# A change to a kernel

A Trainium2 kernel in raw Bass for eight cores. Each change is traced through the code before it is run; then its result is given, and at the end why.

## The inputs

From the reference program:

~~~python
D_MODEL = 1024
BATCH = 2
SEQ = 8192
DEPTH = 2
EPS = 1e-6
NEG_INF = -1e30
CHUNK = 128
A_GROUPS = 4
A_WIDTH = D_MODEL
A_GROUP_DIM = A_WIDTH // A_GROUPS
B_WIDTH = D_MODEL
POOL_WINDOWS = (2, 4, 8, 16)
B_GROUPS = len(POOL_WINDOWS)
B_GROUP_DIM = B_WIDTH // B_GROUPS
MIX0_IN = 3 * A_WIDTH + 2 * B_WIDTH
MIX0_OUT = A_WIDTH + B_WIDTH
N_HEADS = 16
N_KV_HEADS = 4
HEAD_DIM = 64
GQA_GROUP = N_HEADS // N_KV_HEADS
C_WIDTH = N_HEADS * HEAD_DIM
KV_WIDTH = N_KV_HEADS * HEAD_DIM
MIX1_IN = 2 * C_WIDTH + 2 * KV_WIDTH
WINDOW = 128
ATTN_BLOCK = 128
ROPE_THETA = 500000.0
ROT_DIM = HEAD_DIM // 4
kernel_name = "hybrid_gmlp_pool_swa_encoder"
def setup_inputs(seed: int = 0) -> dict:
    key = jax.random.key(seed)
    ks = jax.random.split(key, 16)
    f32 = jnp.float32
    nrm = lambda k, shp, sc: jax.random.normal(k, shp, f32) * sc
    return {
        "x": nrm(ks[0], (BATCH, SEQ, D_MODEL), 1.0),
        "norm_0": 1.0 + nrm(ks[1], (D_MODEL,), 0.05),
        "w_in_0": nrm(ks[2], (D_MODEL, MIX0_IN), D_MODEL ** -0.5),
        "a_v_norm_0": 1.0 + nrm(ks[3], (A_WIDTH,), 0.05),
        "a_spatial_w_0": nrm(ks[4], (A_GROUPS, CHUNK, CHUNK), CHUNK ** -0.5),
        "a_spatial_b_0": 1.0 + nrm(ks[5], (A_GROUPS, CHUNK), 0.1),
        "b_group_w_0": nrm(ks[6], (B_GROUPS, B_GROUP_DIM, B_GROUP_DIM), B_GROUP_DIM ** -0.5),
        "b_scale_0": 1.0 + nrm(ks[7], (B_WIDTH,), 0.05),
        "w_out_0": nrm(ks[8], (MIX0_OUT, D_MODEL), MIX0_OUT ** -0.5),
        "norm_1": 1.0 + nrm(ks[9], (D_MODEL,), 0.05),
        "w_in_1": nrm(ks[10], (D_MODEL, MIX1_IN), D_MODEL ** -0.5),
        "sink_1": nrm(ks[11], (N_HEADS,), 0.5),
        "w_out_1": nrm(ks[12], (C_WIDTH, D_MODEL), C_WIDTH ** -0.5),
        "final_norm": 1.0 + nrm(ks[13], (D_MODEL,), 0.05),
    }
~~~

## The kernel

This version passes the check below. Parts that the changes do not touch are left out, as marked.

~~~python
import numpy as np
import concourse.bass as bass
import concourse.mybir as mybir
from concourse.bass_utils import run_bass_kernel_spmd
from concourse.alu_op_type import AluOpType as ALU
AF = mybir.ActivationFunctionType
F32 = mybir.dt.float32
BF16 = mybir.dt.bfloat16
SBUF_LO = 16512
SBUF_HI = 229344
D = 1024
S_LEN = 8192
NTK = 2304
NTILE = 18
EPS = 1e-6
N_CORES = 8
POOLW = (2, 4, 8, 16)
class Sched:
    def __init__(self, nc):
        self.nc = nc
        self.names = ['pe', 'act', 'dve', 'pool', 'sp']
        self.prog = {e: [] for e in self.names}
        self.cnt = {e: 0 for e in self.names}
        self.sems = {}
        self.known = {e: {} for e in self.names}
        self.lastw = {}
        self.readers = {}
        self.dcount = {}
        self.dkeys = {}
        self.nwaits = 0
    def sem(self, sk):
        if sk not in self.sems:
            self.sems[sk] = self.nc.alloc_semaphore(name=sk.replace(':', '_'))
        return self.sems[sk]
    def _waits(self, eng, reads, writes):
        deps = {}
        def add(sk, v, raw):
            if sk == 'E:' + eng and eng == 'pe':
                return
            if deps.get(sk, 0) < v:
                deps[sk] = v
# ... lines 42 to 60 left out
        return waits
    def _record(self, me, reads, writes):
        for k in reads:
            self.readers.setdefault(k, {})[me[0]] = me[1]
        for k in writes:
            self.lastw[k] = me
            self.readers[k] = {}
    def op(self, eng, fn, reads=(), writes=(), signal=True):
        waits = self._waits(eng, reads, writes)
        sk = 'E:' + eng
        self.sem(sk)
        if signal:
            self.cnt[eng] += 1
            me = (sk, self.cnt[eng])
        else:
            me = (sk, self.cnt[eng] + 1)
        self.prog[eng].append((waits, fn, me if signal else None))
        self._record(me, reads, writes)
    def dma(self, queue, out, in_, reads=(), writes=(), sem=None):
        waits = self._waits(queue, reads, writes)
        sk = 'D:' + sem
        self.sem(sk)
        self.dcount[sk] = self.dcount.get(sk, 0) + 16
        me = (sk, self.dcount[sk])
        self.prog[queue].append((waits, lambda e: e.dma_start(out=out, in_=in_), me))
        self._record(me, reads, writes)
        ks = self.dkeys.setdefault(sk, set())
        ks.update(writes)
        for k in ks:
            if k in self.lastw and self.lastw[k][0] == sk:
                self.lastw[k] = me
    def dma_t(self, out, in_, reads, writes, sem):
        waits = self._waits('sp', reads, writes)
        sk = 'D:' + sem
        self.sem(sk)
        self.dcount[sk] = self.dcount.get(sk, 0) + 16
        me = (sk, self.dcount[sk])
        self.prog['sp'].append((waits, lambda e: e.dma_start_transpose(out=out, in_=in_), me))
        self._record(me, reads, writes)
    def alias(self, new, old):
        m = {}
        for k in old:
            if k in self.lastw:
                sk, v = self.lastw[k]
                m[sk] = max(m.get(sk, 0), v)
            for sk, v in self.readers.get(k, {}).items():
                m[sk] = max(m.get(sk, 0), v)
        for k in new:
            r = self.readers.setdefault(k, {})
            for sk, v in m.items():
                r[sk] = max(r.get(sk, 0), v)
    def wait_all(self, eng, keys):
        waits = self._waits(eng, keys, ())
        self.prog[eng].append((waits, None, None))
    def emit(self, block):
        deco = {'pe': block.tensor, 'act': block.scalar, 'dve': block.vector,
                'pool': block.gpsimd, 'sp': block.sync}
        for e in self.names:
            prog = self.prog[e]
            def body(eng, prog=prog):
                for waits, fn, me in prog:
                    for sk, v in waits:
                        eng.wait_ge(self.sems[sk], v)
                    if fn is not None:
                        inst = fn(eng)
                        if me is not None:
                            inst.then_inc(self.sems[me[0]], 16 if me[0][0] == 'D' else 1)
            deco[e](body)
    def mm(self, out, lhsT, rhs, start, stop, reads, writes, signal=None):
        if signal is None:
            signal = stop
        self.op('pe', lambda e: e.matmul(out, lhsT, rhs, start=start, stop=stop), reads, writes, signal)
    def act(self, out, in_, func, reads, writes, **kw):
        self.op('act', lambda e: e.activation(out=out, in_=in_, func=func, **kw), reads, writes)
    def copy(self, eng, out, in_, reads, writes):
        if eng == 'act':
            self.op('act', lambda e: e.activation(out=out, in_=in_, func=AF.Copy), reads, writes)
        else:
            self.op(eng, lambda e: e.tensor_copy(out=out, in_=in_), reads, writes)
    def tt(self, eng, out, in0, in1, op, reads, writes):
        self.op(eng, lambda e: e.tensor_tensor(out=out, in0=in0, in1=in1, op=op), reads, writes)
    def ts(self, eng, out, in0, s1, s2, op0, op1, reads, writes):
        if op1 is None:
            self.op(eng, lambda e: e.tensor_scalar(out=out, in0=in0, scalar1=s1, scalar2=None, op0=op0),
                    reads, writes)
        else:
            self.op(eng, lambda e: e.tensor_scalar(out=out, in0=in0, scalar1=s1, scalar2=s2, op0=op0, op1=op1),
                    reads, writes)
    def stt(self, out, in0, scalar, in1, op0, op1, reads, writes):
        self.op('dve', lambda e: e.scalar_tensor_tensor(out=out, in0=in0, scalar=scalar, in1=in1,
                                                        op0=op0, op1=op1), reads, writes)
class Region:
    def __init__(self, nc, base, size):
        self.nc, self.base, self.size, self.off = nc, base, size, 0
    def at(self, name, shape, dtype):
        esz = 4 if dtype == F32 else 2
        n = int(np.prod(shape[1:])) * esz
        n = (n + 63) // 64 * 64
        assert self.off + n <= self.size, f"{name}: {self.off + n - self.size} bytes over"
        t = self.nc.alloc_sbuf_tensor_at(name, list(shape), dtype, offset=self.base + self.off)
        self.off += n
        return t
def build():
    nc = bass.Bass("TRN2", target_bir_lowering=False)
    S = Sched(nc)
    def din(name, shape):
        return nc.dram_tensor(name, list(shape), F32, kind="ExternalInput").ap()
# ... lines 168 to 180 left out
    d_gf = din("gf_bc", [128, D])
    d_ident = din("ident", [128, 128])
    d_wsT = din("wsT", [128, 4, 128])
    d_bbc = din("b_bc", [128, 4, 128])
    d_gv = din("gv_col", [128, 8])
    d_bsc = din("bsc_col", [128, 8])
    d_edge = din("edge", [128, 4, 16])
    d_mk = din("masks", [128, 3, 2, 128])
    d_cos = din("cos", [128, NTILE, 16])
    d_sin = din("sin", [128, NTILE, 16])
    d_sink = din("sink_bc", [128, 16])
    out = nc.dram_tensor("out", [16 * 128, D], F32, kind="ExternalOutput").ap()
# ... lines 193 to 195 left out
    sizes[0] = ('C', SBUF_HI - SBUF_LO - total)
    base, at = {}, SBUF_LO
    for name, n in sizes:
        base[name] = (at, n)
        at += n
    def region(name, skip=0, size=None):
        b, n = base[name]
        return Region(nc, b + skip, (n if size is None else skip + size) - skip)
    C = region('C')
    IDF = C.at("IDF", [128, 128], F32)
    ONES = C.at("ONES", [128, 128], F32)
    MHALF = C.at("MHALF", [128, 4], F32)
    ST = C.at("ST", [128, 64], F32)
    R4 = [C.at(f"R4_{i}", [128, 4], F32) for i in range(2)]
    JUNK = C.at("JUNK", [128, D], BF16)
    G0C = C.at("G0C", [128, 8], F32)
    GV = C.at("GV", [128, 8], F32)
    BSC = C.at("BSC", [128, 8], F32)
    EDGE = C.at("EDGE", [128, 4, 16], F32)
    ESK = C.at("ESK", [128, 16], F32)
    DEN = C.at("DEN", [128, 16], F32)
    PS = nc.alloc_psum_tensor("ps", [128, 8, 512], F32)
    PB = [PS[:, i, :] for i in range(8)]
    rr = {'pb': 0, 'st': 0, 'n': 8}
    def next_pb():
        i = rr['pb'] % rr['n']
        rr['pb'] += 1
        return PB[i], f'pb{i}'
    def new_stat():
        i = rr['st']
        rr['st'] += 1
        assert i < 64
        return ST[:, i:i + 1], f'st{i}'
    def rstd_from_sumsq(st, stk):
        S.ts('pool', st, st, 1.0 / D, EPS, ALU.mult, ALU.add, [stk], [stk])
        S.tt('pool', st, st, MHALF[:, 0:1], ALU.pow, [stk, 'mhalf'], [stk])
    def norm_stats(x_ap, xkey):
        st, stk = new_stat()
        S.act(JUNK[:], x_ap, AF.Square, [xkey], ['junk', stk], accum_out=st)
        rstd_from_sumsq(st, stk)
        return st, stk
    GRP = [(0, 272, 256), (256, 512, 512), (768, 512, 512), (1280, 512, 512), (1792, 512, 512)]
    TIL = [(0, t * 128) if t < 2 else (1 + (t - 2) // 4, (t - 2) % 4 * 128) for t in range(NTILE)]
    rh = region('H')
    HT = [rh.at(f"HT{j}", [128, 8, n], BF16) for j, (_, n, _) in enumerate(GRP)]
    rv = region('V')
    XS = [rv.at(f"XS{i}", [128, 8, 512], F32) for i in range(2)]
    X0 = region('V').at("X0", [128, 8, 272], F32)
    VB = region('V').at("VB", [128, NTILE, D], BF16)
    rya = region('YA')
    XS.append(rya.at("XS2", [128, 8, 512], F32))
    SQ = [rya.at(f"SQ{i}", [128, 512], F32) for i in range(4)]
    SA = [rya.at(f"SA{i}", [128, 512], F32) for i in range(2)]
    SB = rya.at("SB", [128, 512], F32)
    DG = rya.at("DG", [128, 512], F32)
    rya = region('YA')
    XB = [rya.at(f"XB{i}", [128, 2320], F32) for i in range(2)]
    TA = rya.at("TA", [128, 2320], F32)
    TB = rya.at("TB", [128, 2320], F32)
    rya, ryb = region('YA'), region('YB')
    YA = [rya.at(f"YA{j}", [128, 8, n], BF16) for j, (_, _, n) in enumerate(GRP)]
    YB = [ryb.at(f"YB{j}", [128, 8, n], BF16) for j, (_, _, n) in enumerate(GRP)]
    rw = region('WA')
    WBG = [rw.at(f"WBG{c}", [128, 8, 128], BF16) for c in range(8)]
    rw = region('WA')
    WV = [rw.at(f"WV{n}", [128, 8, 512], BF16) for n in range(2)]
    WXT = region('WB').at("WXT", [128, 8, 1024], BF16)
    rw = region('WB')
    WUG = [rw.at(f"WUG{i}", [128, 2, 8, 128], BF16) for i in range(3)]
    M1 = [rw.at(f"M1_{i}", [128, 512], F32) for i in range(2)]
    WP = region('WC').at("WP", [128, 8, 1024], BF16)
    WG = region('WG').at("WG", [128, 4, 2, 256], BF16)
    TG = [None, None]
# ... lines 269 to 272 left out
    UC = [rg.at(f"UC{i}", [128, 512], F32) for i in range(2)]
    WO0 = [region('WA').at("WO0A", [128, 8, 1024], BF16), region('WC').at("WO0B", [128, 8, 1024], BF16)]
    WST = C.at("WST", [128, 4, 128], BF16)
    RAK = C.at("RAK", [128, 4, 16], F32)
    BBCat = C.base + C.off
    BBC = C.at("BBC", [128, 4, 128], F32)
    X1 = Region(nc, base['H'][0], base['H'][1] + base['V'][1]).at("X1", [128, NTILE, D], F32)
    def xs(j):
        return XS[j % 3] if j else X0
    def xkey(j, h):
        return f'xs{j % 3}_{h}' if j else f'x0_{h}'
    def load_x(j, after=None):
        if after:
            S.wait_all('sp', [after])
        for h in range(4):
            src = d_xa[j - 1, :, 2 * h:2 * h + 2, :] if j else d_xb[:, 2 * h:2 * h + 2, :]
            S.dma('sp', xs(j)[:, 2 * h:2 * h + 2, :], src, writes=[xkey(j, h)], sem=xkey(j, h))
    def load_wbg(c):
        S.dma('pool', WBG[c][:], d_wbg[c], writes=[f'wbg{c}'], sem=f'wbg{c}')
# ... lines 292 to 297 left out
    for i in range(2):
        S.op('dve', lambda e, i=i: e.memset(R4[i][:], 1.0), writes=[f'r4_{i}'])
    S.wait_all('pool', ['x0_1'])
    for c in range(4):
        load_wbg(c)
# ... lines 303 to 305 left out
        _, n, _ = GRP[j]
# ... lines 307 to 323 left out
    def blocks(n):
        return [(b, min(128, n - 128 * b)) for b in range((n + 127) // 128)]
    def n_col(j):
        _, n, _ = GRP[j]
        sa, sak = SA[j % 2], f'sa{j % 2}'
        r4, r4k = R4[j % 2], f'r4_{j % 2}'
        pc, pck = next_pb()
        for b, m in blocks(n):
            S.mm(pc[0:m, b:b + 1], sa[:, 128 * b:128 * b + m], ONES[:, 0:1], True, True, [sak, 'ones'], [pck],
                 signal=(128 * b + m == n))
        full = n // 128
        S.ts('dve', r4[:, 0:full], pc[:, 0:full], 1.0 / D, EPS, ALU.mult, ALU.add, [pck], [r4k])
        if n % 128:
            m = n % 128
            S.ts('dve', r4[0:m, full:full + 1], pc[0:m, full:full + 1], 1.0 / D, EPS, ALU.mult, ALU.add, [pck], [r4k])
        nb = len(blocks(n))
        S.tt('pool', r4[:, 0:nb], r4[:, 0:nb], MHALF[:, 0:nb], ALU.pow, [r4k, 'mhalf'], [r4k])
        full = n // 128
        S.tt('dve', DG[:, 0:full * 128].rearrange("p (b q) -> p b q", b=full),
             IDF[:].unsqueeze(1).broadcast_to([128, full, 128]),
             r4[:, 0:full].unsqueeze(2).broadcast_to([128, full, 128]), ALU.mult, ['idf', r4k], ['dg'])
        if n % 128:
            m = n % 128
            S.ts('dve', DG[:, full * 128:n], IDF[:, 0:m], r4[:, full:full + 1], None, ALU.mult, None,
                 ['idf', r4k], ['dg'])
    def n_bc(j):
        _, n, _ = GRP[j]
        pr, prk = next_pb()
        S.mm(pr[:, 0:n], ONES[:], DG[:, 0:n], True, True, ['ones', 'dg'], [prk])
        nrm_pr[j] = (pr, prk)
    def n_h(j, kc):
        off, n, _ = GRP[j]
        pr, prk = nrm_pr[j]
        S.stt(HT[j][:, kc, :], xs(j)[:, kc, :], G0C[:, kc:kc + 1], pr[:, 0:n], ALU.mult, ALU.mult,
              [xkey(j, kc // 2), 'g0', prk], [f'ht{j}_{kc}'])
    def gate(j, c):
        off, _, n = GRP[j]
        pg, pgk = next_pb()
        for kc in range(8):
            S.mm(pg[:, 0:n], WBG[c][:, kc, :], HT[j][:, kc, 0:n], kc == 0, kc == 7,
                 [f'ht{j}_{kc}', f'wbg{c}'], [pgk])
        return lambda: S.act(YB[j][:, c, :], pg[:, 0:n], AF.Silu, [pgk], [f'yb{j}_{c}'])
    def fold(m):
        for gp in range(2):
            pw, pwk = next_pb()
            for gi in range(2):
                g = 2 * gp + gi
                for h in range(2):
                    S.mm(pw[:, gi * 256:gi * 256 + 256], WXT[:, 2 * g + h, m * 128:(m + 1) * 128], WG[:, g, h, :],
                         h == 0, h == 1, [f'wxt{g}', 'wg'], [pwk], signal=(gi == 1 and h == 1))
            S.copy('act' if gp else 'dve', WP[:, m, gp * 512:gp * 512 + 512], pw[:, :], [pwk], [f'wp{m}_{gp}'])
    def load_wv(i):
        S.alias([f'wv{i}'], [f'wbg{2 * i}', f'wbg{2 * i + 1}'])
        n, h = i // 2, i % 2
        S.dma('pool', WV[n][:, 4 * h:4 * h + 4, :], d_wv[n, :, 4 * h:4 * h + 4, :], writes=[f'wv{i}'], sem=f'wv{i}')
    def hs(j, *kcs):
        return [lambda kc=kc: n_h(j, kc) for kc in kcs]
    def sqs(j, *kcs):
        return [lambda kc=kc: n_sq(j, kc) for kc in kcs]
    plan = {}
    def put(j, c, *fns):
        plan.setdefault((j, c), []).extend(fns)
    for c in range(4):
        put(0, c, *sqs(1, 2 * c, 2 * c + 1))
    put(0, 3, lambda: n_col(1))
    put(0, 5, lambda: n_bc(1), *hs(1, *range(8)))
    for c, kcs in enumerate(((0, 1, 2), (3, 4, 5), (6, 7))):
        put(1, c, *sqs(2, *kcs))
    put(1, 3, lambda: n_col(2))
    put(1, 5, lambda: n_bc(2), *hs(2, *range(8)))
    for j in (3, 4):
        for i, (a, b) in enumerate(((j - 2, 6), (j - 2, 7), (j - 1, 0), (j - 1, 1))):
            put(a, b, *sqs(j, 2 * i, 2 * i + 1))
        put(j - 1, 3, lambda j=j: n_col(j))
        put(j - 1, 5, lambda j=j: n_bc(j), *hs(j, *range(8)))
    for m in range(8):
        put(4, m, lambda m=m: fold(m))
    for m in range(4):
        put(4, 2 * m + 1, lambda m=m: load_wv(m))
    for kc in range(8):
        n_sq(0, kc)
    n_col(0)
    n_bc(0)
    for kc in range(8):
        n_h(0, kc)
    S.wait_all('pool', ['xs1_1'])
    for c in range(4, 8):
        load_wbg(c)
    load_x(2, 'wbg5')
    S.alias([f'xs0_{h}' for h in range(4)], [f'x0_{h}' for h in range(4)])
    load_x(3, 'xs2_1')
    for j in range(5):
        for c in range(8):
# ... lines 417 to 420 left out
            if (j, c) == (0, 7):
                load_x(4, 'xs0_1')
                S.dma('sp', BSC[:], d_bsc[:, :], writes=['bsc'], sem='c_bsc')
                S.dma('sp', EDGE[:], d_edge[:, :, :], writes=['edge'], sem='c_edge')
                S.dma('sp', BBC[:], d_bbc[:, :, :], writes=['bbc'], sem='c_bbc')
                S.dma('sp', GV[:], d_gv[:, :], writes=['gv'], sem='c_gv')
                S.dma('sp', ESK[:], d_sink[:, :], writes=['esk'], sem='c_esk')
            if (j, c) == (2, 3):
                S.wait_all('pool', ['xs1_1'])
                S.dma('pool', WG[:], d_wg[:, :, :, :], writes=['wg'], sem='c_wg')
                for h in range(4):
                    S.dma('pool', WXT[:, 2 * h:2 * h + 2, :], d_wxt[h], writes=[f'wxt{h}'], sem=f'wxt{h}')
                S.dma('pool', WST[:], d_wsT[:, :, :], writes=['wst'], sem='c_wst')
    for g, w in enumerate(POOLW):
        S.ts('dve', BSC[:, 2 * g:2 * g + 2], BSC[:, 2 * g:2 * g + 2], 1.0 / w, None, ALU.mult, None, ['bsc'], ['bsc'])
    def load_ug(c):
        S.dma('pool', WUG[c % 3][:], d_wug[c], writes=[f'wug{c % 3}'], sem=f'wug{c % 3}')
# ... lines 438 to 444 left out
        for j, (off, n, _) in enumerate(GRP):
# ... lines 446 to 455 left out
    def pooling(c, xi):
# ... lines 457 to 459 left out
        N = NTK + 16
# ... lines 461 to 477 left out
        for j, (off, _, n) in enumerate(GRP):
            S.stt(YB[j][:, c, :], dst[:, 8 + off:8 + off + n], BSC[:, c:c + 1], YB[j][:, c, :], ALU.mult, ALU.mult,
                  [dk, 'bsc', f'yb{j}_{c}'], [f'yb{j}_{c}'])
    def v_tile(t):
        j, off = TIL[t]
        for nb in range(2):
            pv, pvk = next_pb()
            for kc in range(8):
                S.mm(pv[:, :], HT[j][:, kc, off:off + 128], WV[nb][:, kc, :], kc == 0, kc == 7,
                     [f'ht{j}_{kc}', f'wv{2 * nb + kc // 4}'], [pvk])
            S.act(VB[:, t, nb * 512:(nb + 1) * 512], pv[:, :], AF.Gelu_apprx_tanh, [pvk], [f'vb{t}'])
        st, stk = norm_stats(VB[:, t, :], f'vb{t}')
        return lambda: S.act(VB[:, t, :], VB[:, t, :], AF.Copy, [f'vb{t}', stk], [f'vb{t}'], scale=st)
# ... lines 491 to 503 left out
        for _ in range(quota[i]):
# ... lines 505 to 513 left out
    def load_wo0(i):
        S.dma('pool', WO0[i // 4][:, 2 * (i % 4):2 * (i % 4) + 2, :], d_wo0[i], writes=[f'wo0_{i}'], sem=f'wo0_{i}')
    it = 0
    for c in range(8):
        hd = c // 2
        wug, wk = WUG[c % 3], f'wug{c % 3}'
        for j, (off, _, n) in enumerate(GRP):
# ... lines 521 to 533 left out
            for t in range(nt):
                T = off // 128 + t
                S.mm(ps[:, t * 128:(t + 1) * 128], VB[:, T, c * 128:(c + 1) * 128], WST[:, hd, :], True, True,
                     [f'vb{T}', 'wst'], [psk], signal=(t == nt - 1))
            S.stt(M1[i][:, 0:n].rearrange("p (t i) -> p t i", t=nt), ps[:, 0:n].rearrange("p (t i) -> p t i", t=nt),
                  GV[:, c:c + 1], BBC[:, hd:hd + 1, :].broadcast_to([128, nt, 128]), ALU.mult, ALU.add,
                  [psk, 'gv', 'bbc'], [f'm1_{i}'])
            S.tt('pool', M1[i][:, 0:n], M1[i][:, 0:n], UC[i][:, 0:n], ALU.mult, [f'm1_{i}', f'uc{i}'], [f'm1_{i}'])
            S.stt(YA[j][:, c, :], M1[i][:, 0:n], 0.5, TG[i][:, 0:n], ALU.mult, ALU.mult, [f'm1_{i}', f'tg{i}'],
                  [f'ya{j}_{c}'])
        if c + 3 < 8:
            load_ug(c + 3)
# ... lines 546 to 549 left out
    at = 0
    for j, (_, n, _) in enumerate(GRP):
        spans.append((at, at + 16 * n, [f'ht{j}_{kc}' for kc in range(8)]))
        at += 16 * n
# ... lines 554 to 556 left out
    for T in range(1, NTILE + 1):
        lo, hi = 4096 * (T - 1), 4096 * T
        S.alias([f'x1_{T}'], [k for a, z, ks in spans if a < hi and z > lo for k in ks])
    def load_x1(T):
        S.dma('sp', X1[:, T - 1, :], d_x[(T - 1) * 128:T * 128, :], writes=[f'x1_{T}'], sem=f'x1_{T % 6}')
    for T in range(1, 9):
        load_x1(T)
    def grp_keys(nm, j):
        return [f'{nm}{j}_{c}' for c in range(8)]
    def blk(nm, j):
        return base[nm][0] + (4096 + 8192 * (j - 1) if j else 0)
    W1 = {}
    W1N = ['kv', 'q0', 'q1', 'g0', 'g1']
    W1at = {'kv': base['WB'][0], 'q0': base['WB'][0] + 8192, 'q1': blk('YA', 1), 'g0': blk('YB', 1),
            'g1': blk('YA', 2), 'o0': blk('YB', 2), 'o1': blk('YA', 4)}
    for nm, b in W1at.items():
        W1[nm] = nc.alloc_sbuf_tensor_at(f"W1{nm}", [128, 8, 512], BF16, offset=b)
    def load_w1(nm, old):
        S.alias([f'w1{nm}'], old)
        src = d_w1[W1N.index(nm)] if nm in W1N else d_wo1[int(nm[1])]
        for h in range(2):
            S.dma('pool', W1[nm][:, 4 * h:4 * h + 4, :], src[:, 4 * h:4 * h + 4, :], writes=[f'w1{nm}'], sem=f'w1{nm}')
    r = region('WG')
    G1 = r.at("G1", [128, D], F32)
    r = region('L')
    COS = r.at("COS", [128, NTILE, 16], F32)
    SIN = r.at("SIN", [128, NTILE, 16], F32)
    MK = r.at("MK", [128, 3, 2, 128], BF16)
    r = Region(nc, blk('YB', 3), 8192)
    HB1 = r.at("HB1", [128, D], BF16)
    HT1 = [r.at(f"HT1_{i}", [128, 8, 128], BF16) for i in range(3)]
    RAQ = Region(nc, base['C'][0], 1024).at("RAQ", [128, 16, 16], F32)
    r = Region(nc, blk('YA', 3), 8192)
    QKB = r.at("QKB", [128, 20, 64], BF16)
    RB = r.at("RB", [128, 20, 16], F32)
    KT = [r.at(f"KT{i}", [128, 2, 128], BF16) for i in range(4)]
    VV = [r.at(f"VV{i}", [128, 4, 66], BF16) for i in range(4)]
    r = Region(nc, blk('YA', 0), 4096)
    YB1 = r.at("YB1", [128, D], BF16)
    YT = r.at("YT", [128, 8, 128], BF16)
    r = Region(nc, blk('YB', 0), 4096)
    HT1.append(r.at("HT1_3", [128, 8, 128], BF16))
    QT = [r.at("QT0", [128, 8, 128], BF16), None]
    r = Region(nc, blk('YB', 4), 8192 + 16384)
    QT[1] = r.at("QT1", [128, 8, 128], BF16)
    GF = r.at("GF", [128, D], F32)
    OB = [r.at("OB0", [128, D], F32), None]
    SG = [r.at(f"SG{i}", [128, D], BF16) for i in range(2)]
    TGB = [r.at("TGB0", [128, 512], F32), None]
    ORAW = r.at("ORAW", [128, 16, 65], F32)
    TGB[1] = Region(nc, BBCat, 2048).at("TGB1", [128, 512], F32)
    r = region('WC')
    PTG = [r.at(f"PTG{i}", [128, 2, 3, 512], BF16) for i in range(2)]
    OB[1] = r.at("OB1", [128, D], F32)
    S.alias(['g1'], ['uc0', 'uc1'])
    S.dma('sp', G1[:], d_g1[:, :], writes=['g1'], sem='c_g1')
    S.alias(['cos', 'sin', 'mk'], ['tg0', 'tg1'])
    S.dma('sp', COS[:], d_cos[:, :, :], writes=['cos'], sem='c_cos')
    S.dma('sp', SIN[:], d_sin[:, :, :], writes=['sin'], sem='c_sin')
    S.dma('pool', MK[:], d_mk[:, :, :, :], writes=['mk'], sem='c_mk')
    for T in range(9, NTILE + 1):
        load_x1(T)
    wb_keys = ['wug0', 'wug1', 'wug2', 'm1_0', 'm1_1']
    def out0_tile(T):
        t = T - 1
        j, o = TIL[t]
        cs = slice(o, o + 128)
        for nb in range(2):
            po, pok = next_pb()
            for k in range(16):
                y, yk = (YA[j], f'ya{j}_{k}') if k < 8 else (YB[j], f'yb{j}_{k - 8}')
                S.mm(po[:, :], y[:, k % 8, cs], WO0[k // 8][:, k % 8, nb * 512:(nb + 1) * 512], k == 0, k == 15,
                     [yk, f'wo0_{k // 2}'], [pok])
            S.tt('dve', X1[:, t, nb * 512:(nb + 1) * 512], po[:, :], X1[:, t, nb * 512:(nb + 1) * 512], ALU.add,
                 [pok, f'x1_{T}'], [f'x1_{T}'])
    def load_late(T):
        if T == 2:
            load_w1('kv', wb_keys)
            S.alias(['y1_0', 'y1_1', 'yt'], grp_keys('ya', 0))
            S.alias(['ht13', 'qt0'], grp_keys('yb', 0))
        elif T == 4:
            load_w1('q0', wb_keys)
        elif T == 6:
            load_w1('q1', grp_keys('ya', 1))
            load_w1('g0', grp_keys('yb', 1))
        elif T == 10:
            load_w1('g1', grp_keys('ya', 2))
            load_w1('o0', grp_keys('yb', 2))
        elif T == 14:
            S.alias(['hb1', 'ht10', 'ht11', 'ht12'], grp_keys('yb', 3))
            S.alias(['ra0', 'ra1'], ['idf', 'ones'])
            S.alias(['qknk', 'qkn0', 'qkn1', 'qkrk', 'qkr0', 'qkr1', 'rbk', 'rb0', 'rb1'] +
                    [f'{nm}{i}' for nm in ('kt', 'vv', 'vones') for i in range(4)], grp_keys('ya', 3))
            for i in range(4):
                S.op('pool', lambda e, i=i: e.memset(VV[i][:, :, 64:65], 2.0), writes=[f'vones{i}'])
        elif T == 18:
            load_w1('o1', grp_keys('ya', 4))
            S.alias(['qt1', 'gf', 'ob0'] + [f'sg{i}_{h}' for i in range(2) for h in range(2)] +
                    ['tgb0'] + [f'oraw{g}' for g in range(4)], grp_keys('yb', 4) + [f'wo0_{i}' for i in range(4)])
            S.alias(['tgb1'], ['bbc'])
            S.dma('sp', GF[:], d_gf[:, :], writes=['gf'], sem='c_gf')
            S.alias([f'ptg{p}_{j}' for p in range(2) for j in range(3)] + ['ob1'], [f'wo0_{i}' for i in range(4, 8)])
    S.act(ESK[:], ESK[:], AF.Exp, ['esk'], ['esk'])
    S.ts('dve', ESK[:], ESK[:], 2.0, None, ALU.mult, None, ['esk'], ['esk'])
    ring = {'sc': 0, 'pr': 0}
    BANK_PO = 4
    b_st = {}
    def proj_bank():
        i = 5 + ring['pr'] % 3
        ring['pr'] += 1
        return PB[i], f'pb{i}'
    def b_s(T):
        b_st[T] = norm_stats(X1[:, T - 1, :], f'x1_{T}')
    def b_h(T):
        st, stk = b_st[T]
        S.stt(HB1[:], X1[:, T - 1, :], st, G1[:], ALU.mult, ALU.mult, [f'x1_{T}', stk, 'g1'], ['hb1'])
    def b_htr(T):
        HTt, htk = HT1[(T - 1) % 4], f'ht1{(T - 1) % 4}'
        S.dma_t(HTt[:, :, :], HB1[:, :], ['hb1'], [htk], 't' + htk)
    def b_proj(T, nm):
        HTt, htk = HT1[(T - 1) % 4], f'ht1{(T - 1) % 4}'
        p, pk = proj_bank()
        for kc in range(8):
            S.mm(p[:, :], HTt[:, kc, :], W1[nm][:, kc, :], kc == 0, kc == 7, [htk, f'w1{nm}'], [pk])
        return p, pk
    def b_rot(T, p4, pk, hs, nh, tag):
        cosb = COS[:, T - 1:T, :].broadcast_to([128, nh, 16])
        sinb = SIN[:, T - 1:T, :].broadcast_to([128, nh, 16]).rearrange("p h (t d) -> p h t d", t=2)
        swp = p4[:, :, 0:16].rearrange("p h (t d) -> p h t d", t=2)[:, :, ::-1, :]
        ra = RAK[:, :, :] if tag == 'k' else RAQ[:, hs, :]
        S.tt('dve', ra, p4[:, :, 0:16], cosb, ALU.mult, [pk, 'cos'], ['ra' + tag])
        S.tt('dve', RB[:, hs, :].rearrange("p h (t d) -> p h t d", t=2), swp, sinb, ALU.mult, [pk, 'sin'], ['rb' + tag])
        S.tt('pool', QKB[:, hs, 0:16], ra, RB[:, hs, :], ALU.add, ['ra' + tag, 'rb' + tag], ['qkr' + tag])
    def b_kv(T):
        p, pk = b_proj(T, 'kv')
        S.copy('act', VV[T % 4][:, :, 0:64], p[:, 256:512].rearrange("p (g d) -> p g d", g=4), [pk], [f'vv{T % 4}'])
        p4 = p[:, 0:256].rearrange("p (g d) -> p g d", g=4)
        S.copy('act', QKB[:, 16:20, 16:64], p4[:, :, 16:64], [pk], ['qknk'])
        b_rot(T, p4, pk, slice(16, 20), 4, 'k')
    def b_q(T, qb):
        p, pk = b_proj(T, f'q{qb}')
        p4 = p.rearrange("p (i d) -> p i d", i=8)
        S.copy('act', QKB[:, qb * 8:qb * 8 + 8, 16:64], p4[:, :, 16:64], [pk], [f'qkn{qb}'])
        b_rot(T, p4, pk, slice(qb * 8, qb * 8 + 8), 8, f'{qb}')
    def b_g(T, gb):
        sg, sgk = SG[T % 2], f'sg{T % 2}_{gb}'
        p, pk = b_proj(T, f'g{gb}')
        tg, tgk = TGB[gb], f'tgb{gb}'
        S.act(tg[:], p[:, :], AF.Tanh, [pk], [tgk], scale=0.5)
        S.stt(sg[:, gb * 512:(gb + 1) * 512], tg[:], 1.0, p[:, :], ALU.add, ALU.mult, [tgk, pk], [sgk])
    def b_ktr(T):
        S.dma_t(KT[T % 4][:, :, :], QKB[:, 16:20, :].rearrange("p h d -> p (h d)"), ['qknk', 'qkrk'],
                [f'kt{T % 4}'], f'tkt{T % 4}')
    def b_qtr(T):
        S.dma_t(QT[T % 2][:, :, :], QKB[:, 0:16, :].rearrange("p h d -> p (h d)"),
                ['qkn0', 'qkr0', 'qkn1', 'qkr1'], [f'qt{T % 2}'], f'tqt{T % 2}')
    def b_sc(Tq, pr, j):
        qt, qtk = QT[Tq % 2], f'qt{Tq % 2}'
        Tk = Tq - 1 + j
        b0 = 2 * (ring['sc'] % 2)
        ring['sc'] += 1
        ptg, ptgk = PTG[pr], f'ptg{pr}_{j}'
        pks = [f'pb{b0}', f'pb{b0 + 1}']
        for gi in range(2):
            S.mm(PB[b0 + gi], KT[Tk % 4][gi * 64:gi * 64 + 64, pr, :],
                 qt[gi * 64:gi * 64 + 64, 4 * pr:4 * pr + 4, :].rearrange("p c q -> p (c q)"), True, True,
                 [f'kt{Tk % 4}', qtk], [pks[gi]], signal=(gi == 1))
        S.act(ptg[:, :, j, :], PS[:, b0:b0 + 2, :], AF.Exp, pks, [ptgk], scale=0.125)
        if j != 1:
            mk = MK[:, 1 if Tq == 2 else (2 if Tq == 17 else 0), j // 2:j // 2 + 1, :]
            v = ptg[:, :, j, :].rearrange("p g (h q) -> p g h q", h=4)
            S.tt('dve', v, v, mk.unsqueeze(1).broadcast_to([128, 2, 4, 128]), ALU.mult, [ptgk, 'mk'], [ptgk])
    def b_av(Tq, g):
        pr, gi = g // 2, g % 2
        po, pok = (PB[BANK_PO], f'pb{BANK_PO}') if Tq < 17 else proj_bank()
        for hh in range(4):
            for j in range(3):
                Tk = Tq - 1 + j
                S.mm(po[:, hh * 65:(hh + 1) * 65], PTG[pr][:, gi, j, hh * 128:(hh + 1) * 128],
                     VV[Tk % 4][:, g, 0:65], j == 0, j == 2,
                     [f'ptg{pr}_{j}', f'vv{Tk % 4}', f'vones{Tk % 4}'], [pok], signal=(hh == 3 and j == 2))
        S.copy('act', ORAW[:, g * 4:(g + 1) * 4, :], po[:, 0:260].rearrange("p (h d) -> p h d", h=4),
               [pok], [f'oraw{g}'])
    def b_norm(Tq, pr):
        sg, sgk = SG[Tq % 2], f'sg{Tq % 2}_{pr}'
        hs = slice(pr * 8, pr * 8 + 8)
        ok = [f'oraw{2 * pr}', f'oraw{2 * pr + 1}']
        S.tt('dve', DEN[:, hs], ORAW[:, hs, 64], ESK[:, hs], ALU.add, ok + ['esk'], [f'den{pr}'])
        S.op('dve', lambda e: e.reciprocal(out=DEN[:, hs], in_=DEN[:, hs]), [f'den{pr}'], [f'den{pr}'])
        S.tt('dve', ORAW[:, hs, 0:64], ORAW[:, hs, 0:64], DEN[:, hs].unsqueeze(2).broadcast_to([128, 8, 64]),
             ALU.mult, ok + [f'den{pr}'], ok)
        y = YB1[:, pr * 512:(pr + 1) * 512].rearrange("p (h d) -> p h d", h=8)
        S.tt('pool' if pr == 0 else 'dve', y, ORAW[:, hs, 0:64],
             sg[:, pr * 512:(pr + 1) * 512].rearrange("p (h d) -> p h d", h=8), ALU.mult, ok + [sgk], [f'y1_{pr}'])
    def b_ytr(Tq):
        S.dma_t(YT[:, :, :], YB1[:, :], ['y1_0', 'y1_1'], ['yt'], 'tyt')
    def b_out(Tq, nb):
        ob, obk = OB[Tq % 2], f'ob{Tq % 2}'
        p, pk = proj_bank()
        for c in range(8):
            S.mm(p[:, :], YT[:, c, :], W1[f'o{nb}'][:, c, :], c == 0, c == 7, ['yt', f'w1o{nb}'], [pk])
        S.tt('dve', ob[:, nb * 512:(nb + 1) * 512], p[:, :], X1[:, Tq - 1, nb * 512:(nb + 1) * 512],
             ALU.add, [pk, f'x1_{Tq}'], [obk])
        if nb == 1:
            b_st[f'f{Tq}'] = norm_stats(ob[:], obk)
    def b_fin(Tq):
        ob, obk = OB[Tq % 2], f'ob{Tq % 2}'
        st, stk = b_st[f'f{Tq}']
        S.stt(ob[:], ob[:], st, GF[:], ALU.mult, ALU.mult, [obk, stk, 'gf'], [obk])
        S.dma('sp', out[(Tq - 2) * 128:(Tq - 1) * 128, :], ob[:], reads=[obk], writes=[f'out{Tq}'], sem=f'out{Tq % 2}')
    def b_ytr_last(pr):
        S.dma_t(HT1[1][:, 4 * pr:4 * pr + 4, :], YB1[:, pr * 512:(pr + 1) * 512], [f'y1_{pr}'], ['ht11', f'yl{pr}'],
                f'tyl{pr}')
    def b_out_last():
        ob = OB[1]
        ps = [proj_bank() for _ in range(2)]
        for pr in range(2):
            for nb, (p, pk) in enumerate(ps):
                for c in range(4 * pr, 4 * pr + 4):
                    S.mm(p[:, :], HT1[1][:, c, :], W1[f'o{nb}'][:, c, :], c == 0, c == 7, [f'yl{pr}', f'w1o{nb}'], [pk])
        parts = []
        for nb, (p, pk) in enumerate(ps):
            cs = slice(nb * 512, (nb + 1) * 512)
            S.tt('dve', ob[:, cs], p[:, :], X1[:, 16, cs], ALU.add, [pk, 'x1_17'], [f'obl{nb}'])
            st, stk = new_stat()
            S.act(JUNK[:, cs], ob[:, cs], AF.Square, [f'obl{nb}'], ['junk', stk], accum_out=st)
            parts.append((st, stk))
        for nb in range(2):
            cs = slice(nb * 512, (nb + 1) * 512)
            S.tt('dve', TGB[nb][:], ob[:, cs], GF[:, cs], ALU.mult, [f'obl{nb}', 'gf'], [f'tgb{nb}'])
        (st, stk), (s2, s2k) = parts
        S.tt('pool', st, st, s2, ALU.add, [stk, s2k], [stk])
        rstd_from_sumsq(st, stk)
        rows = slice(15 * 128, 16 * 128)
        S.act(TGB[0][:], TGB[0][:], AF.Copy, ['tgb0', stk], ['tgb0'], scale=st)
        S.dma('sp', out[rows, 0:512], TGB[0][:], reads=['tgb0'], writes=['out17'], sem='out1')
        S.ts('dve', TGB[1][:], TGB[1][:], st, None, ALU.mult, None, ['tgb1', stk], ['tgb1'])
        S.dma('sp', out[rows, 512:1024], TGB[1][:], reads=['tgb1'], writes=['out17b'], sem='outb')
    for T in range(1, 15):
        out0_tile(T)
        b_s(T)
        load_late(T)
    rr['n'] = 4
    b_h(1)
    out0_tile(15)
    b_s(15)
    b_htr(1)
    b_h(2)
    out0_tile(16)
    b_s(16)
    b_kv(1)
    b_htr(2)
    b_h(3)
    out0_tile(17)
    b_ktr(1)
    b_kv(2)
    b_htr(3)
    b_h(4)
    b_q(2, 0)
    b_q(2, 1)
    b_s(17)
    b_ktr(2)
    b_htr(4)
    b_qtr(2)
    out0_tile(18)
    load_late(18)
    b_kv(3)
    b_s(18)
    b_ktr(3)
    for Tq in range(2, 18):
        kv, q, prev, last = Tq + 2 <= 18, Tq + 1 <= 17, Tq > 2, Tq == 17
        if prev:
            b_ytr(Tq - 1)
        b_sc(Tq, 0, 1)
        b_sc(Tq, 0, 0)
        if kv:
            b_kv(Tq + 2)
        if last:
            b_g(Tq, 0)
        b_sc(Tq, 0, 2)
        if q:
            b_q(Tq + 1, 0)
        if kv:
            b_ktr(Tq + 2)
        b_sc(Tq, 1, 1)
        if q:
            b_q(Tq + 1, 1)
        if last:
            b_g(Tq, 1)
        b_sc(Tq, 1, 0)
        b_av(Tq, 0)
        if Tq + 3 <= 18:
            b_h(Tq + 3)
        if q:
            b_qtr(Tq + 1)
        if not last:
            b_g(Tq, 0)
        b_sc(Tq, 1, 2)
        if Tq + 3 <= 18:
            b_htr(Tq + 3)
        if last:
            b_out(Tq - 1, 0)
        b_av(Tq, 1)
        if not last:
            b_g(Tq, 1)
        b_norm(Tq, 0)
        if last:
            b_ytr_last(0)
        elif prev:
            b_out(Tq - 1, 0)
        b_av(Tq, 2)
        if prev:
            b_out(Tq - 1, 1)
        if Tq > 3:
            b_fin(Tq - 2)
        b_av(Tq, 3)
        b_norm(Tq, 1)
    b_ytr_last(1)
    b_fin(16)
    b_out_last()
    S.wait_all('sp', [f'out{Tq}' for Tq in range(2, 18)] + ['out17b'])
    return finish(nc, S)
def finish(nc, S):
    with nc.Block() as block:
        S.emit(block)
    return nc
def _perm_q(w):
    w = w.copy()
    q = w[:, 0:1024].reshape(1024, 16, 64)
    order = []
    for pr in range(2):
        for i in range(4):
            order += [8 * pr + i, 8 * pr + 4 + i]
    w[:, 0:1024] = q[:, order].reshape(1024, 1024)
    return w
def _prep(inputs):
    f = lambda a: np.ascontiguousarray(np.asarray(a, dtype=np.float32))
    x = f(inputs["x"])
    w0 = f(inputs["w_in_0"])
    w1 = _perm_q(f(inputs["w_in_1"]))
    wo0 = f(inputs["w_out_0"])
    wo1 = f(inputs["w_out_1"])
    def rows(a):
        return a.reshape(-1, 128, a.shape[1]).transpose(1, 0, 2)
    common = {
# ... lines 902 to 907 left out
        "wo0": f(np.stack([rows(wo0[i * 256:(i + 1) * 256]) for i in range(8)])),
        "w1": f(np.stack([rows(w1[:, o:o + 512]) for o in (1024, 0, 512, 1536, 2048)])),
        "wo1": f(np.stack([rows(wo1[:, n * 512:(n + 1) * 512]) for n in range(2)])),
        "g0_col": f(f(inputs["norm_0"]).reshape(8, 128).T),
# ... lines 912 to 945 left out
        edge = np.ones((128, 4, 16), np.float32)
# ... lines 947 to 959 left out
_NC_CACHE = {}
def kernel(**inputs):
    maps = _prep(inputs)
    if "nc" not in _NC_CACHE:
        _NC_CACHE["nc"] = build()
    nc = _NC_CACHE["nc"]
    res = run_bass_kernel_spmd(nc, maps, core_ids=list(range(N_CORES)))
    outp = np.empty((2, S_LEN, D), np.float32)
    for c in range(N_CORES):
        b, q = c // 4, c % 4
        outp[b, q * 2048:(q + 1) * 2048] = res.results[c]["out"]
    return outp
~~~

## The check

Each version is built for the chip and then run in the instruction-level simulator with its race detector on. The run must end, and the outputs must be finite and agree with the reference within bounds. A version can fail by a data race, a semaphore race, a deadlock, NaN or inf, wrong values, a read of memory that it has not written, or a refusal by the build. The simulator fills memory that was never written with NaN and refuses most reads of bytes that still belong to an earlier tile.

## Change 1, to the kernel above

~~~diff
--- before.py
+++ after.py
@@ -130,6 +130,8 @@
         if signal is None:
             signal = stop
         self.op('pe', lambda e: e.matmul(out, lhsT, rhs, start=start, stop=stop), reads, writes, signal)
+    def tr(self, out, in_, ident, reads, writes, signal=True):
+        self.op('pe', lambda e: e.transpose(out, in_, ident), list(reads) + ['ident'], writes, signal)
     def act(self, out, in_, func, reads, writes, **kw):
         self.op('act', lambda e: e.activation(out=out, in_=in_, func=func, **kw), reads, writes)
     def copy(self, eng, out, in_, reads, writes):
@@ -211,6 +213,7 @@
     G0C = C.at("G0C", [128, 8], F32)
     GV = C.at("GV", [128, 8], F32)
     BSC = C.at("BSC", [128, 8], F32)
+    EDGEat = C.base + C.off
     EDGE = C.at("EDGE", [128, 4, 16], F32)
     ESK = C.at("ESK", [128, 16], F32)
     DEN = C.at("DEN", [128, 16], F32)
@@ -387,15 +390,14 @@
         put(0, c, *sqs(1, 2 * c, 2 * c + 1))
     put(0, 3, lambda: n_col(1))
     put(0, 5, lambda: n_bc(1), *hs(1, *range(8)))
-    for c, kcs in enumerate(((0, 1, 2), (3, 4, 5), (6, 7))):
-        put(1, c, *sqs(2, *kcs))
-    put(1, 3, lambda: n_col(2))
-    put(1, 5, lambda: n_bc(2), *hs(2, *range(8)))
+    put(0, 7, *sqs(2, 0, 1, 2, 3))
+    put(1, 0, *sqs(2, 4, 5, 6, 7))
     for j in (3, 4):
-        for i, (a, b) in enumerate(((j - 2, 6), (j - 2, 7), (j - 1, 0), (j - 1, 1))):
+        for i, (a, b) in enumerate(((j - 2, 5), (j - 2, 6), (j - 2, 7), (j - 1, 0))):
             put(a, b, *sqs(j, 2 * i, 2 * i + 1))
-        put(j - 1, 3, lambda j=j: n_col(j))
-        put(j - 1, 5, lambda j=j: n_bc(j), *hs(j, *range(8)))
+    for j in (2, 3, 4):
+        put(j - 1, 2, lambda j=j: n_col(j))
+        put(j - 1, 4, lambda j=j: n_bc(j), *hs(j, *range(8)))
     for m in range(8):
         put(4, m, lambda m=m: fold(m))
     for m in range(4):
@@ -572,12 +574,14 @@
     for nm, b in W1at.items():
         W1[nm] = nc.alloc_sbuf_tensor_at(f"W1{nm}", [128, 8, 512], BF16, offset=b)
     def load_w1(nm, old):
-        S.alias([f'w1{nm}'], old)
+        if old:
+            S.alias([f'w1{nm}_{h}' for h in range(2)], old)
         src = d_w1[W1N.index(nm)] if nm in W1N else d_wo1[int(nm[1])]
         for h in range(2):
-            S.dma('pool', W1[nm][:, 4 * h:4 * h + 4, :], src[:, 4 * h:4 * h + 4, :], writes=[f'w1{nm}'], sem=f'w1{nm}')
+            S.dma('pool', W1[nm][:, 4 * h:4 * h + 4, :], src[:, 4 * h:4 * h + 4, :], writes=[f'w1{nm}_{h}'], sem=f'w1{nm}_{h}')
     r = region('WG')
     G1 = r.at("G1", [128, D], F32)
+    IDENT = Region(nc, EDGEat, 256).at("IDENT", [128, 128], BF16)
     r = region('L')
     COS = r.at("COS", [128, NTILE, 16], F32)
     SIN = r.at("SIN", [128, NTILE, 16], F32)
@@ -613,6 +617,8 @@
     S.alias(['cos', 'sin', 'mk'], ['tg0', 'tg1'])
     S.dma('sp', COS[:], d_cos[:, :, :], writes=['cos'], sem='c_cos')
     S.dma('sp', SIN[:], d_sin[:, :, :], writes=['sin'], sem='c_sin')
+    S.alias(['ident'], ['edge'])
+    S.dma('pool', IDENT[:], d_ident[:, :], writes=['ident'], sem='c_idb')
     S.dma('pool', MK[:], d_mk[:, :, :, :], writes=['mk'], sem='c_mk')
     for T in range(9, NTILE + 1):
         load_x1(T)
@@ -650,7 +656,7 @@
             for i in range(4):
                 S.op('pool', lambda e, i=i: e.memset(VV[i][:, :, 64:65], 2.0), writes=[f'vones{i}'])
         elif T == 18:
-            load_w1('o1', grp_keys('ya', 4))
+            S.alias(['w1o1_0', 'w1o1_1'], grp_keys('ya', 4))
             S.alias(['qt1', 'gf', 'ob0'] + [f'sg{i}_{h}' for i in range(2) for h in range(2)] +
                     ['tgb0'] + [f'oraw{g}' for g in range(4)], grp_keys('yb', 4) + [f'wo0_{i}' for i in range(4)])
             S.alias(['tgb1'], ['bbc'])
@@ -677,7 +683,7 @@
         HTt, htk = HT1[(T - 1) % 4], f'ht1{(T - 1) % 4}'
         p, pk = proj_bank()
         for kc in range(8):
-            S.mm(p[:, :], HTt[:, kc, :], W1[nm][:, kc, :], kc == 0, kc == 7, [htk, f'w1{nm}'], [pk])
+            S.mm(p[:, :], HTt[:, kc, :], W1[nm][:, kc, :], kc == 0, kc == 7, [htk, f'w1{nm}_{kc // 4}'], [pk])
         return p, pk
     def b_rot(T, p4, pk, hs, nh, tag):
         cosb = COS[:, T - 1:T, :].broadcast_to([128, nh, 16])
@@ -754,39 +760,56 @@
         ob, obk = OB[Tq % 2], f'ob{Tq % 2}'
         p, pk = proj_bank()
         for c in range(8):
-            S.mm(p[:, :], YT[:, c, :], W1[f'o{nb}'][:, c, :], c == 0, c == 7, ['yt', f'w1o{nb}'], [pk])
+            S.mm(p[:, :], YT[:, c, :], W1[f'o{nb}'][:, c, :], c == 0, c == 7, ['yt', f'w1o{nb}_{c // 4}'], [pk])
         S.tt('dve', ob[:, nb * 512:(nb + 1) * 512], p[:, :], X1[:, Tq - 1, nb * 512:(nb + 1) * 512],
              ALU.add, [pk, f'x1_{Tq}'], [obk])
-        if nb == 1:
-            b_st[f'f{Tq}'] = norm_stats(ob[:], obk)
+    def b_fst(Tq):
+        b_st[f'f{Tq}'] = norm_stats(OB[Tq % 2][:], f'ob{Tq % 2}')
     def b_fin(Tq):
         ob, obk = OB[Tq % 2], f'ob{Tq % 2}'
         st, stk = b_st[f'f{Tq}']
         S.stt(ob[:], ob[:], st, GF[:], ALU.mult, ALU.mult, [obk, stk, 'gf'], [obk])
         S.dma('sp', out[(Tq - 2) * 128:(Tq - 1) * 128, :], ob[:], reads=[obk], writes=[f'out{Tq}'], sem=f'out{Tq % 2}')
-    def b_ytr_last(pr):
-        S.dma_t(HT1[1][:, 4 * pr:4 * pr + 4, :], YB1[:, pr * 512:(pr + 1) * 512], [f'y1_{pr}'], ['ht11', f'yl{pr}'],
-                f'tyl{pr}')
-    def b_out_last():
+    def b_norm_last(g):
+        hs = slice(g * 4, g * 4 + 4)
+        cs = slice(g * 256, (g + 1) * 256)
+        sgk = f'sg1_{g // 2}'
+        S.tt('dve', DEN[:, hs], ORAW[:, hs, 64], ESK[:, hs], ALU.add, [f'oraw{g}', 'esk'], [f'den{g}'])
+        S.op('dve', lambda e: e.reciprocal(out=DEN[:, hs], in_=DEN[:, hs]), [f'den{g}'], [f'den{g}'])
+        S.tt('dve', ORAW[:, hs, 0:64], ORAW[:, hs, 0:64], DEN[:, hs].unsqueeze(2).broadcast_to([128, 4, 64]),
+             ALU.mult, [f'oraw{g}', f'den{g}'], [f'oraw{g}'])
+        S.tt('dve', YB1[:, cs].rearrange("p (h d) -> p h d", h=4), ORAW[:, hs, 0:64],
+             SG[1][:, cs].rearrange("p (h d) -> p h d", h=4), ALU.mult, [f'oraw{g}', sgk], [f'yl{g}', f'y1_{g // 2}'])
+    ps_last = []
+    def b_ytr_last(g):
+        p, pk = proj_bank()
+        pt = p.bitcast(BF16)
+        for c in range(2):
+            S.tr(pt[:, c * 128:(c + 1) * 128], YB1[:, g * 256 + c * 128:g * 256 + (c + 1) * 128], IDENT[:], [f'yl{g}'], [pk],
+                 signal=(c == 1))
+        S.copy('act', HT1[1][:, 2 * g:2 * g + 2, :].rearrange("p c q -> p (c q)"), pt[:, 0:256], [pk], ['ht11', f'ytl{g}'])
+    def b_out_last(g):
+        if not ps_last:
+            ps_last.extend((PB[i], f'pb{i}') for i in (0, 1))
+        for nb, (p, pk) in enumerate(ps_last):
+            for c in range(2 * g, 2 * g + 2):
+                S.mm(p[:, :], HT1[1][:, c, :], W1[f'o{nb}'][:, c, :], c == 0, c == 7, [f'ytl{g}', f'w1o{nb}_{c // 4}'], [pk])
+    def b_end():
         ob = OB[1]
-        ps = [proj_bank() for _ in range(2)]
-        for pr in range(2):
-            for nb, (p, pk) in enumerate(ps):
-                for c in range(4 * pr, 4 * pr + 4):
-                    S.mm(p[:, :], HT1[1][:, c, :], W1[f'o{nb}'][:, c, :], c == 0, c == 7, [f'yl{pr}', f'w1o{nb}'], [pk])
         parts = []
-        for nb, (p, pk) in enumerate(ps):
+        for nb, (p, pk) in enumerate(ps_last):
             cs = slice(nb * 512, (nb + 1) * 512)
             S.tt('dve', ob[:, cs], p[:, :], X1[:, 16, cs], ALU.add, [pk, 'x1_17'], [f'obl{nb}'])
             st, stk = new_stat()
             S.act(JUNK[:, cs], ob[:, cs], AF.Square, [f'obl{nb}'], ['junk', stk], accum_out=st)
             parts.append((st, stk))
+        (st, stk), (s2, s2k) = parts
+        S.ts('pool', st, st, 1.0 / D, EPS, ALU.mult, ALU.add, [stk], [stk])
         for nb in range(2):
             cs = slice(nb * 512, (nb + 1) * 512)
             S.tt('dve', TGB[nb][:], ob[:, cs], GF[:, cs], ALU.mult, [f'obl{nb}', 'gf'], [f'tgb{nb}'])
-        (st, stk), (s2, s2k) = parts
-        S.tt('pool', st, st, s2, ALU.add, [stk, s2k], [stk])
-        rstd_from_sumsq(st, stk)
+        S.stt(st, s2, 1.0 / D, st, ALU.mult, ALU.add, [stk, s2k], [stk])
+        S.tt('pool', st, st, MHALF[:, 0:1], ALU.pow, [stk, 'mhalf'], [stk])
         rows = slice(15 * 128, 16 * 128)
         S.act(TGB[0][:], TGB[0][:], AF.Copy, ['tgb0', stk], ['tgb0'], scale=st)
         S.dma('sp', out[rows, 0:512], TGB[0][:], reads=['tgb0'], writes=['out17'], sem='out1')
@@ -798,31 +821,31 @@
         load_late(T)
     rr['n'] = 4
     b_h(1)
+    b_htr(1)
     out0_tile(15)
     b_s(15)
-    b_htr(1)
     b_h(2)
+    b_kv(1)
+    b_htr(2)
+    b_ktr(1)
     out0_tile(16)
     b_s(16)
-    b_kv(1)
-    b_htr(2)
     b_h(3)
-    out0_tile(17)
-    b_ktr(1)
+    b_htr(3)
     b_kv(2)
-    b_htr(3)
-    b_h(4)
     b_q(2, 0)
     b_q(2, 1)
+    b_ktr(2)
+    b_qtr(2)
+    out0_tile(17)
     b_s(17)
-    b_ktr(2)
+    b_h(4)
     b_htr(4)
-    b_qtr(2)
+    b_kv(3)
+    b_ktr(3)
     out0_tile(18)
+    b_s(18)
     load_late(18)
-    b_kv(3)
-    b_s(18)
-    b_ktr(3)
     for Tq in range(2, 18):
         kv, q, prev, last = Tq + 2 <= 18, Tq + 1 <= 17, Tq > 2, Tq == 17
         if prev:
@@ -834,6 +857,8 @@
         if last:
             b_g(Tq, 0)
         b_sc(Tq, 0, 2)
+        if Tq > 3:
+            b_fst(Tq - 2)
         if q:
             b_q(Tq + 1, 0)
         if kv:
@@ -857,12 +882,32 @@
         if last:
             b_out(Tq - 1, 0)
         b_av(Tq, 1)
-        if not last:
-            b_g(Tq, 1)
+        if Tq == 2:
+            load_w1('o1', None)
+        if last:
+            b_norm_last(0)
+            b_norm_last(1)
+            b_av(Tq, 2)
+            b_out(Tq - 1, 1)
+            b_norm_last(2)
+            b_av(Tq, 3)
+            b_ytr_last(0)
+            b_ytr_last(1)
+            b_ytr_last(2)
+            b_norm_last(3)
+            b_out_last(0)
+            b_out_last(1)
+            b_out_last(2)
+            b_fin(Tq - 2)
+            b_ytr_last(3)
+            b_fst(Tq - 1)
+            b_out_last(3)
+            b_fin(Tq - 1)
+            b_end()
+            break
+        b_g(Tq, 1)
         b_norm(Tq, 0)
-        if last:
-            b_ytr_last(0)
-        elif prev:
+        if prev:
             b_out(Tq - 1, 0)
         b_av(Tq, 2)
         if prev:
@@ -871,9 +916,6 @@
             b_fin(Tq - 2)
         b_av(Tq, 3)
         b_norm(Tq, 1)
-    b_ytr_last(1)
-    b_fin(16)
-    b_out_last()
     S.wait_all('sp', [f'out{Tq}' for Tq in range(2, 18)] + ['out17b'])
     return finish(nc, S)
 def finish(nc, S):
~~~

### Trace

**1. Hunks in order.**
- `tr` adds a PE transpose that also reads key `ident`.
- `EDGEat` records EDGE's address.
- The norm plan moves `n_sq`, `n_col`, `n_bc` and `n_h` of groups 2 to 4 earlier (SA, SQ, DG, XS).
- `load_w1` gets a key and semaphore per half, and the alias becomes optional.
- IDENT (bf16) is laid over EDGE and loaded on the pool queue.
- `load_late(18)` aliases `w1o1_0/1`; the load itself moves to Tq == 2.
- `b_fst` is split out of `b_out`.
- The last tile gets `b_norm_last`, PE transposes through proj banks (5 to 7), accumulation in banks 0 and 1, and `b_end`. The DMA transposes `tyl0/1` go.
- The preamble to the attention loop is reordered, and Tq = 17 takes its own branch ending in `break`.

**2. IDENT.** Does it fit and is it written first? EDGE is 4·16·4 = 256 bytes and IDENT is 128·2 = 256 bytes. `S.alias(['ident'], ['edge'])` carries the pooling readers, which were recorded earlier. The source is F32 and the target BF16, so this is a casting DMA; it is on `pool`, where a cast is legal. `tr` appends `'ident'` to its reads, so `c_idb` is waited on.

**3. Norm plan.** Does any group read x too early? Squares of group 2 at (0,7) read XS2, whose load is issued before the loop. Group 3 squares run at (1,5), (1,6), (1,7), (2,0); `n_col(3)` is at (2,2), `n_bc(3)` and `n_h(3)` at (2,4), before gate(3). Group 4 squares begin at (2,5), after `load_x(4)` at (0,7), which follows the XS1 readers `n_h(1)` of (0,5). SA0 goes from group 2, read at (1,2), to group 4 at (2,5), and DG stays under key `dg`. The body of `n_sq` is left out, so its SQ rotation is not judged.

**4. Weight halves.** `b_proj` reads `w1{nm}_{kc // 4}`: kc 0..3 give half 0 and kc 4..7 half 1, matching the slices `4 * h:4 * h + 4`. `b_out` uses `c // 4` likewise. For o1, the alias after `out0_tile(18)` includes the last readers of YA4, and `load_w1('o1', None)` at Tq = 2 inherits them from the keys. Its first reader is `b_out(2, 1)` in trip Tq = 3. Ordered.

**5. Preamble.** `b_kv(1)` through `b_kv(3)` now precede `load_late(18)`. They touch QKB, RB, VV and RAK; the shared YA3 buffers were aliased at T = 14. `b_qtr(2)` writes QT0, aliased at T = 2, and `b_htr(4)` writes HT1_3, also aliased at T = 2. QT1, SG and ORAW are first written in the loop, after the T = 18 alias. `out0_tile` rotates over banks 0..3 and projections over 5..7, so they share none.

**6. `b_fst`.** At Tq = 4 it takes OB[0] of tile 2, written in trip 3; `b_fin(2)` follows in the same trip. At Tq = 17 `b_fst(15)` precedes `b_fin(15)`, and `b_fst(16)` comes after both `b_out(16, 0)` and `b_out(16, 1)`. No missing `b_st` entry.

**7. `b_norm_last`.** DEN keys change from halves to quarters: DEN[8:12] was `den1` and is now `den2`. Does an older reader escape? The multiply of `b_norm(16, 1)` reads it, then the following DVE op reads `oraw2/3`, which that multiply wrote, so a DVE wait on it stands between. YB1 writes also name `y1_0` or `y1_1`, so they wait for the reader `b_ytr(16)`. SG[1] is from `b_g(17, 0)` and `b_g(17, 1)`, both issued earlier. Covered.

**8. PE transposes.** Input, identity and the `bitcast` output are BF16, so the output has the input's dtype. Each output is 128 unit-step elements starting at byte 0 or 256 of a bank, an aligned even run, which the Trainium skill's PSUM page says lands properly. ACT reads bf16 from PSUM, legal. For g = 3 the chunks are HT1[1][:, 6:8], from YB1 columns 768..1023, matching W1 rows c·128+p. HT1[1] last held tile 18 ((18−1) % 4 = 1), read by `b_kv(18)` at Tq = 16; the copy writes `ht11` and waits for that.

**9. Banks 0 and 1.** All `b_sc` calls precede `b_out_last(0)`, whose first matmuls write `pb0`, `pb1` and wait for the Exp readers. start is c = 0 only, stop c = 7 only; intervening transposes use banks 5..7, so they cannot clear those bits. The unsignalled matmuls name the next PE count. After `b_out_last(2)` that is the transpose pair of `b_ytr_last(3)`, which needs DVE's `yl3`; that DVE op waits on no such count. No cycle.

**10. OB[1] in `b_end`.** Who used it last, and under which name? `b_fin(15)` has 15 % 2 = 1: it writes OB[1] as `ob1`, then `S.dma('sp', out[...], ob[:], reads=[obk], ..., sem=f'out{Tq % 2}')` records a reader of `ob1` on `D:out1`. `b_end` then does `S.tt('dve', ob[:, cs], p[:, :], X1[:, 16, cs], ..., [f'obl{nb}'])`. Keys `obl0` and `obl1` appear in no `alias`, so `readers['ob1']` is not consulted and no wait on `D:out1` comes from this op.

**11. Is there an indirect order?** Before the change, `b_ytr_last(1)` sat on the sp queue behind the store of tile 15, and the last matmuls waited on its `tyl1` semaphore. DVE's add waited on those matmuls. The Trainium skill's DMA page says that within one queue of one engine a completed later descriptor implies an earlier one has finished reading, so that was a link to the store's source read, as far as the same engines carry both transfers.

**12. The same chain after the change.** The removed block takes `tyl0/1` with it. The order is now `b_out_last(2)`, `b_fin(15)`, `b_ytr_last(3)`, `b_fst(16)`, `b_out_last(3)`, `b_fin(16)`, `b_end`. DVE's add waits for PE on bank 0. PE waits for ACT's copy; that copy waits for PE transposes; those wait for DVE's `yl3`, produced before `b_fin(15)`. None waits on a DMA issued after the store. `b_fin(16)` works on OB[0], whose earlier store is `D:out0`, and its own store on sp is not waited on by DVE. The only wait on a later `out1` value is the final one on sp.

So the DMA read of OB[1] for tile 15 and the DVE write of OB[1] for tile 17 have no ordering path. Being behind `b_fin(15)` in DVE order does not say that the store's input has been read.

**13. Remaining arithmetic.** `st/D + EPS` on pool, then `s2/D + st` on DVE, then pow on pool gives the rstd of the sum, chained on `stk`. TGB keys follow `b_g(17)`. `break` skips only the ordinary tail, and `out2..out17`, `out17b` are all written. These hold.

**14. Weighing.** Values, space, operands and waits for progress all close. What stays open is at least one unordered pair on OB[1], present on every schedule as a missing edge: the store of tile 15 against the first adds of `b_end`. The forecast is that the race detector reports it. The remaining doubt is whether its treatment of a DMA's source read supplies an order that the printed waits do not.

Verdict before the run: it fails with a data race (chance of passing: 23 in 100).

### Result

The version failed with a data race.

~~~text
RaceCondition: Single-core race (core 0)
WRITE(OB1_157) without proper synchronization with prior op READ(OB1_157) that updates D_out1 to 112, but this WRITE only waited on D_out1 >= 96. The prior op is SDMA packets on HWDGE queue of SP (qSPDynamicHW) engines 0,1,2,3,4,5,6,7,8,9,10,11,12,13,14,15 (#127 on engine 0).
Prior Instruction I-9433 :  SP DMACopy out=[dt.float32@out_set+1703936:[[1024, 128], [1, 1024]]] in=[dt.float32@OB1_157_set:[[1024, 128], [1, 1024]]] queue=qSPDynamicHW mode=Copy oob_is_err=True cce_op=AluOpType.bypass single_packet=False ant_dge_precooked=True  update:S[D_out1]+=16
Current Instruction I-8401 : DVE TensorTensor out=[dt.float32@OB1_157_set:[[1024, 128], [1, 512]]] in=[dt.float32@ps_set:[[4096, 128], [1, 512]], dt.float32@X1_115_set+16384:[[18432, 128], [1, 512]]] op=AluOpType.add  update:S[E_dve]++1
~~~

## Trying a fix

Step 10 found it, and steps 11 and 12 found no other order: the store of tile 15 reads OB1_157 and brings D_out1 to 7·16 = 112, while I-8401, the first add of `b_end`, had only 96. Aliasing `obl0` and `obl1` to `ob1` supplies the wait.

~~~diff
--- before.py
+++ after.py
@@ -796,4 +796,5 @@
                 S.mm(p[:, :], HT1[1][:, c, :], W1[f'o{nb}'][:, c, :], c == 0, c == 7, [f'ytl{g}', f'w1o{nb}_{c // 4}'], [pk])
     def b_end():
+        S.alias(['obl0', 'obl1'], ['ob1'])
         ob = OB[1]
         parts = []
~~~

The alias runs after `b_fin(15)` has been recorded, so the first add waits for D_out1 at 112. That store needs only earlier DVE work, so no cycle arises. The `out17` store follows the add through the statistics, so its increment to 128 is ordered after the new wait. No space is added. The remaining risk is a later race in the last stores or a wrong value that the first stop hid; neither is visible in the printed lines. Chance of passing: 91 in 100.

The patched version passed the check.

The pass confirms that the alias supplies the missing order and that this check finds no fault left in the patched version; the patched version was not run on a chip. It cures the fault. The first add of `b_end` now waits until the store of tile 15 is complete, so their overlap is given up, which reuse of OB[1] requires. All of change 1 stays.

## Why change 1 failed

The deciding rule, that DVE may overwrite a buffer which a DMA on the sp queue reads only after a wait that orders the DMA's read before the write, comes from the message; the DMA page of the Trainium skill names the completion semaphore as the author's ordering. Before the change, the last matmuls waited on a later transpose of the same queue, and that protected the add: on each ring that carries both, a later packet's write comes after an earlier packet's read. Change 1 removed that transpose, and the keys `obl0` and `obl1` put no direct wait in its place. On a chip, a late store would send sums of tile 17 into tile 15's rows: real harm, not run.

The trace in hindsight. The forecast was right, and by the real cause. Steps 10 to 12 decided it and hold. The result settles the doubt in step 14: with neither a wait on the store nor a wait on a later DMA of its rings, the detector does not order the store's source read before the add. Steps 2 and 7 lean on left-out lines (the edge readers in pooling, and same-engine waits in `_waits`), and step 3 leaves the SQ rotation of `n_sq` open; the patched version passes with those parts unchanged.

To carry over. When a change removes a DMA whose completion later work waited on, list the earlier DMAs on the same rings whose source reads it also covered, and look for buffers rewritten under a key different from the one the pending store recorded.
